# A change to a kernel

A Trainium2 kernel in raw Bass. Each change is traced through the code before it is run; then its result is given, and at the end why.

## The inputs

From the reference program:

~~~python
D_MODEL = 1024
BATCH = 1
SEQ = 512
DEPTH = 2
A_HEADS = 4
A_HEAD_DIM = 256
A_WIDTH = A_HEADS * A_HEAD_DIM
A_CHUNK = 64
CONV_WIDTH = 4
B_GROUPS = 4
B_GROUP_DIM = 256
B_WIDTH = B_GROUPS * B_GROUP_DIM
POOL_WINDOWS = (2, 4, 8, 16)
C_HEADS = 16
C_HEAD_DIM = 64
C_WIDTH = C_HEADS * C_HEAD_DIM
KV_RANK = 256
IDX_HEADS = 4
IDX_DIM = 64
TOP_K_MAX = 256
Q_BLOCK = 128
NUM_BUCKETS = 32
MAX_DISTANCE = 128
EPS = 1e-6
N_EVEN = (DEPTH + 1) // 2
N_ODD = DEPTH // 2
EVEN_SPLITS = (A_WIDTH, A_WIDTH, A_WIDTH, A_WIDTH, A_WIDTH, 2 * A_HEADS, B_WIDTH, B_WIDTH)
EVEN_IN = sum(EVEN_SPLITS)
ODD_SPLITS = (C_WIDTH, KV_RANK, IDX_HEADS * IDX_DIM, IDX_DIM, IDX_HEADS, C_WIDTH)
ODD_IN = sum(ODD_SPLITS)
N_MIXERS = 2
N_HEADS = 16
HEAD_DIM = 64
ATTN_WIDTH = N_HEADS * HEAD_DIM
A_KV_HEADS = 2
A_WINDOW = 128
B_KV_HEADS = 2
CMP_BLOCK = 32
CMP_STRIDE = 16
CMP_HIDDEN = 256
SEL_BLOCK = 64
SEL_TOPK = 16
SEL_LOCAL = 2
B_WINDOW = 512
REL_BUCKETS = 32
REL_MAX_DIST = 1024
def setup_inputs(seed=0):
    out = dict(first_inputs(seed))
    for name, value in second_inputs(seed + 1).items():
        if name != "x":
            out[name + "_2"] = value
    return out
def setup_inputs(seed=0):
    import zlib
    import numpy as np
    out = dict(_drawn_inputs(seed))
    spreads = {}
    factors = {'e_g_head': 5.278,
     'e_s_pool': 6.232,
     'o_norm': 4.941,
     'o_g_kv': 8.0,
     'o_g_q': 8.0,
     'o_g_k': 8.0,
     'attn_norm_2': 6.037,
     'a_b_qkv_2': 24.584,
     'a_sinks_2': 64.0,
     'a_b_o_2': 22.432,
     'b_cmp_pos_2': 200.0,
     'rel_table_2': 4.307,
     'ffn_norm_2': 8.0,
     'ffn_w_gu_2': 3.24,
     'ffn_w_down_2': 3.22,
     'b_w_in_2': 8.0,
     'b_cmp_w1_2': 8.0,
     'b_cmp_w2_2': 8.0,
     'b_w_o_2': 8.0}
    for name, (base, spread) in spreads.items():
        noise = np.random.default_rng([zlib.crc32(name.encode()), seed]).standard_normal(out[name].shape)
        drawn = base * np.exp(spread * noise) if base else spread * noise
        out[name] = jnp.asarray(drawn.astype(out[name].dtype))
    for name, factor in factors.items():
        out[name] = (out[name] * factor).astype(out[name].dtype)
    return out
~~~

## The kernel

This version passes the check below. Parts that the changes do not touch are left out, as marked.

~~~python
import math
from contextlib import ExitStack
import numpy as np
import concourse.bass as bass
from concourse import mybir
F32 = mybir.dt.float32
F32R = mybir.dt.float32r
ALU = mybir.AluOpType
ACT = mybir.ActivationFunctionType
AX_X = mybir.AxisListType.X
P = 128
SEQ = 512
DM = 1024
MT = DM // P
QT = SEQ // P
# ... lines 16 to 20 left out
HD = 64
NH = 16
TOPK = 128
DFF = 2816
NCMP = 31
# ... lines 26 to 31 left out
BIAS_L = 640
# ... lines 33 to 35 left out
SUM_BANK = 3
class Signal:
    def __init__(self, sem, base):
        self.sem = sem
        self.base = base
    def at(self, n):
        return n + self.base
    def advance(self, n):
        self.base += n
    def take(self, n):
        view = Signal(self.sem, self.base)
        self.base += n
        return view
class Stage:
    def on_sp(self, sp):
        pass
# ... lines 52 to 73 left out
    def __init__(self, slot, blocks, loads, need, units):
        self.slot, self.blocks, self.loads, self.need, self.units = slot, blocks, loads, need, units
class Dense(Stage):
    def __init__(self, k, name, x_hi, x_lo, steps, ready=None, readers=None, scale=None, beside=(), spread=None, evicted=None):
        self.k, self.name, self.x_hi, self.x_lo, self.steps = k, name, x_hi, x_lo, steps
        self.ready, self.scale, self.beside, self.spread, self.evicted = ready, scale, beside, spread, evicted
# ... lines 80 to 82 left out
        self.sizes, self.together, self.first, self.last = spec["sizes"], spec["together"], spec["first"], spec["last"]
# ... lines 84 to 90 left out
    def done(self, n=None, steps=None):
        k = self.k
        if n is None:
            n = self.tiles - 1
        before = k.tile_steps[self.tile0 + n][0]
        return CREDIT + before + (len(self.steps(n)) if steps is None else steps)
# ... lines 97 to 105 left out
        before, _, units = k.tile_steps[self.tile0 + n]
        summed, evac = k.sig("tile_summed"), k.sig("tile_steps")
        for i, (engine, step) in enumerate(self.steps(n)):
# ... lines 109 to 181 left out
    def __init__(self, k, added):
        self.k, self.added = k, added
        self.summed, self.var = k.sig("norm_summed").take(1), k.sig("norm_var").take(1)
        self.std, self.inv = k.sig("norm_std").take(1), k.sig("norm_inv").take(1)
# ... lines 186 to 201 left out
    def __init__(self, k, at):
        self.k, self.at = k, at
        self.made, self.added = k.sig("squares_made").take(MT), k.sig("squares_added").take(MT - 1)
# ... lines 205 to 207 left out
        k, evac = self.k, self.k.sig("tile_steps")
# ... lines 209 to 221 left out
    def __init__(self, k, n, src, hi, lo):
        self.k, self.n, self.src, self.hi, self.lo = k, n, src, hi, lo
        self.high, self.low = k.sig("x_high").take(n), k.sig("x_low").take(n)
# ... lines 225 to 235 left out
    def __init__(self, k, name, pairs, waits=()):
        self.k, self.pairs, self.waits = k, pairs, waits
        self.landed = k.sig(name).take(16 * len(pairs))
    def on_sp(self, sp):
        for dst, src in self.pairs:
            sp.dma_start(dst, src, allow_slow_non_contiguous=True).then_inc(self.landed.sem, 16)
    def wait(self, eng):
        eng.wait_ge(self.landed.sem, self.landed.at(16 * len(self.pairs)))
# ... lines 244 to 250 left out
    def __init__(self, k, xin, arrived):
        self.k, self.xin, self.arrived = k, xin, arrived
        self.turned, self.kept = k.sig("x_turned").take(MT), k.sig("x_kept").take(MT)
        self.high, self.low = k.sig("x_high").take(MT), k.sig("x_low").take(MT)
        self.made, self.added = k.sig("squares_made").take(MT), k.sig("squares_added").take(MT - 1)
# ... lines 256 to 304 left out
    def __init__(self, k, tab, hot, vec, inputs):
        self.k, self.tab, self.hot, self.vec, self.inputs = k, tab, hot, vec, inputs
        self.made, self.kept = k.sig("bias_made").take(3), k.sig("bias_kept").take(6)
# ... lines 308 to 330 left out
    def __init__(self, k, u, win, cnt, pooled, made, loads):
        self.k, self.u, self.win, self.cnt, self.pooled, self.made, self.loads = k, u, win, cnt, pooled, made, loads
    def pool(self, pool, n):
        if n == 0:
            pool.wait_ge(self.k.sig("tile_steps").sem, self.made)
# ... lines 336 to 338 left out
    def __init__(self, k, index, top):
        self.k, self.index, self.top = k, index, top
        self.found, self.marked = k.sig("idx_found").take(MT * 3), k.sig("idx_marked").take(MT * 3)
# ... lines 342 to 349 left out
class Arrived(Stage):
    def __init__(self, loads):
        self.loads = loads
    def on_sp(self, sp):
        self.loads.wait(sp)
class After(Stage):
    def __init__(self, k, dense):
# ... lines 357 to 362 stand in the diff
        self.made = k.sig("window_bias").take(2)
    def on_dve(self, dve):
        self.loads.wait(dve)
        self.k.nc.vector.tensor_scalar(self.bqs, self.bq, -HD ** -0.5, None, ALU.mult).then_inc(self.made.sem, 1)
        self.k.nc.vector.tensor_scalar(self.sink, self.sink, -1.0, None, ALU.mult).then_inc(self.made.sem, 1)
    def on_act(self, act):
        act.wait_ge(self.made.sem, self.made.at(2))
class Latent(Stage):
    def __init__(self, k, ckv, gain, hi, lo):
        self.k, self.ckv, self.gain, self.hi, self.lo = k, ckv, gain, hi, lo
        self.squared, self.summed = k.sig("latent_squared").take(2), k.sig("latent_summed").take(1)
        self.root, self.scaled = k.sig("latent_root").take(3), k.sig("latent_scaled").take(2)
        self.high, self.low = k.sig("x_high").take(2), k.sig("x_low").take(2)
# ... lines 376 to 407 left out
class Kernel:
# ... lines 409 to 412 left out
        self.banks = ctx.enter_context(nc.psum_tensor("banks", [P, 8, 512], F32))
        self.ps = [self.banks[:, i, :] for i in range(8)]
# ... lines 415 to 418 left out
        self.tile_steps = []
    def place(self, name, shape, dt, at):
        self.stage_n += 1
        return self.nc.alloc_sbuf_tensor_at(f"{name}_{self.stage_n}", shape, dt, offset=at)
    def sb(self, ctx, name, shape, dt=F32):
        at = self.room_used
# ... lines 425 to 430 left out
    def sig(self, name):
        if name not in self.signals:
            credit = CREDIT if name in CREDITED else 0
            self.signals[name] = Signal(self.ctx.enter_context(self.nc.semaphore(name)), credit)
        return self.signals[name]
    def block(self):
        return self.nc.Block(no_gpsimd_drain=True)
# ... lines 438 to 440 left out
            def _(sp):
                for stage in stages:
                    stage.on_sp(sp)
            @block.scalar
            def _(act):
                for stage in stages:
                    stage.on_act(act)
            @block.tensor
            def _(pe):
                for stage in stages:
                    stage.on_pe(pe)
            @block.vector
            def _(dve):
                for stage in stages:
                    stage.on_dve(dve)
            @block.gpsimd
            def _(pool):
                for stage in stages:
                    stage.on_pool(pool)
    def load(self, pairs):
        loads = Loads(self, "small_loads", pairs)
        with self.block() as block:
            @block.sync
            def _(sp):
                loads.on_sp(sp)
                loads.wait(sp)
    def turn(self, tiles, src, dst):
        nc, turned, kept = self.nc, self.sig("tile_turned"), self.sig("tile_kept")
        with self.block() as block:
            @block.tensor
            def _(pe):
                for m in range(tiles):
                    pe.wait_ge(kept.sem, kept.at(m - 1))
                    for t in range(4):
                        ins = nc.tensor.transpose(self.banks[:, m % 2, t * P:(t + 1) * P], src(m, t), self.ident[:, :])
                    ins.then_inc(turned.sem, 1)
            @block.vector
            def _(dve):
                for m in range(tiles):
                    dve.wait_ge(turned.sem, turned.at(m + 1))
                    nc.vector.tensor_copy(dst(m), self.ps[m % 2][:, :].rearrange("p (t c) -> p t c", t=4)).then_inc(kept.sem, 1)
        turned.advance(tiles)
        kept.advance(tiles)
    def norm_heads(self, x, heads, width, member, spread, gain, scaled_gain=None, scale=None):
# ... lines 485 to 494 left out
            def _(act):
                for m in range(MT):
                    act.wait_ge(summed.sem, summed.at(m - 1))
                    nc.scalar.activation(sq[:, m % 2, :], x[:, m, :], ACT.Square).then_inc(squared.sem, 1)
                act.wait_ge(root.sem, root.at(1))
                nc.scalar.activation(rs[:, 0, :], rs[:, 0, :], ACT.Sqrt).then_inc(root.sem, 1)
# ... lines 501 to 591 left out
        for to, src in chunk.loads:
# ... lines 593 to 610 left out
    def keep(self, dst, scale=None):
# ... lines 612 to 635 left out
        self.scale = lambda: RowScale(self, squares.all_added())
        self.stream_ready = lambda pe, m: pe.wait_ge(self.sig("tile_steps").sem, dense.done(m))
# ... lines 638 to 642 left out
        self.ident = tensor("ident", [P, P])
# ... lines 644 to 648 left out
        self.xs_at = self.room_used
# ... lines 650 to 660 left out
            def _(pool):
                for n in CREDITED:
                    pool.sem_inc(self.signals[n].sem, CREDIT)
                nc.gpsimd.memset(self.ones[:, :], 1.0).then_inc(started, 1)
                pool.wait_ge(started, 1)
# ... lines 666 to 729 left out
            def gate(n):
                return [("dve", lambda ps: nc.vector.tensor_tensor(tmp[:, n % 2, :], ps, rb, ALU.mult)),
                        ("act", lambda ps: nc.scalar.activation(tmp[:, n % 2, :], tmp[:, n % 2, :], ACT.Silu)),
                        ("dve", lambda ps: nc.vector.scalar_tensor_tensor(yb[:, n, :], yb[:, n, :], spool[:, n:n + 1],
                                                                          tmp[:, n % 2, :], ALU.mult, ALU.mult))]
            self.fuse(Dense(self, "e_zb", xh, xl, gate, spread=(0, (8, 8))))
            with ExitStack() as c2:
                vt = self.sb(c2, "vt", [P, QT, DM])
# ... lines 738 to 742 left out
                    gi = self.sb(c3, "gates", [4, 2, 512])
# ... lines 744 to 784 left out
            def _(dve):
                nc.vector.tensor_scalar(ap, ap, -1.0, None, ALU.mult).then_inc(negated.sem, 1)
    def clear(self, ap):
        nc, cleared = self.nc, self.sig("cleared")
        with self.block() as block:
            @block.vector
            def _(dve):
                nc.vector.memset(ap, 0.0).then_inc(cleared.sem, 1)
    def pool(self, pool, u, win, cnt, pooled):
        nc, step = self.nc, self.sig("pool_step")
# ... lines 795 to 813 left out
        nc, mixed, kept = self.nc, self.sig("pool_mixed"), self.sig("pool_kept")
# ... lines 815 to 826 left out
            def _(act):
                for m in range(MT):
                    act.wait_ge(mixed.sem, m + 1)
                    nc.scalar.activation(yb[:, m, :], self.ps[m % 2][:, :], ACT.Copy).then_inc(kept.sem, 1)
# ... lines 831 to 837 left out
        t0, t1, F, a, M, m, one, em = [rowsT[:, k, :] for k in range(8)]
# ... lines 839 to 869 left out
            def _(pe):
                pe.wait_ge(row.sem, 8)
                for t in range(4):
                    ins = nc.tensor.transpose(self.ps[0][:, 4 * t:4 * t + 4], a[:, t * P:(t + 1) * P], self.ident[0:4, 0:4])
                ins.then_inc(colsum.sem, 1)
            @block.sync
            def _(sp):
                sp.wait_ge(row.sem, 12)
                sp.dma_start(scratch[0], M).then_inc(stored.sem, 16)
                sp.dma_start(scratch[1], em).then_inc(stored.sem, 16)
                sp.wait_ge(stored.sem, 32)
    def recall(self, c, qk, vt, acol, ha):
        nc, scratch = self.nc, self.d["s_rows"]
        spread, floors = self.sig("gate_rows_spread"), self.sig("gate_floors_spread")
        kh = self.sb(c, "kh", [P, 2, 512])
        vh = self.sb(c, "vh", [P, QT, 256])
        W = self.sb(c, "Wst", [P, QT, 512])
# ... lines 887 to 892 left out
        scores, gaps, decays = self.sig("mem_scores"), self.sig("mem_gaps"), self.sig("mem_decays")
        weighed, masked = self.sig("mem_weighed"), self.sig("mem_masked")
        read, tail = self.sig("mem_read"), self.sig("mem_tail")
        with self.block() as block:
# ... lines 897 to 942 left out
            def _(pool):
                with pool.Fori(0, 4) as h:
                    for s in range(QT):
                        pool.wait_ge(weighed.sem, h * 4 + (s + 1 + CREDIT))
                        nc.gpsimd.tensor_tensor(W[:, s, 0:P], W[:, s, 0:P], tri[:, :], ALU.mult).then_inc(masked.sem, 1)
            @block.tensor
            def _(pe):
                with pe.Fori(0, 4) as h:
                    pe.wait_ge(k_staged.sem, h + (1 + CREDIT))
                    for s in range(QT):
# ... lines 953 to 957 left out
                        ins.then_inc(scores.sem, 1)
# ... lines 959 to 961 left out
                    for o, lhs in ((4, None), (2, 0), (3, 1)):
                        for s in range(QT):
                            n, t = 512 - s * P, s * P
                            st = self.ones[:, :] if lhs is None else vh[:, s, lhs * P:(lhs + 1) * P]
                            ins = nc.tensor.matmul(self.ps[o][:, t:512], st, W[:, s, 0:n], start=(s == 0),
                                                   stop=(s == QT - 1))
                        ins.then_inc(read.sem, 1)
    def spread_bias(self, act, a, heads):
        first, n = heads
        if (a, first) == (0, 0):
            act.wait_ge(self.sig("bias_spread").sem, 16)
# ... lines 973 to 979 stand in the diff
        TURN, MIX, FINISH = 3, 4, 5
        sg = self.sig
        landed = [sg("att_bias0"), sg("att_bias1")]
        scores, logits = sg("att_scores"), sg("att_logits")
        probs, dens = sg("att_probs"), sg("att_dens")
# ... lines 985 to 999 stand in the diff
            block = c.enter_context(self.block())
            def S(s, x):
                return self.banks[:, 2 * (s % 2) + x, :]
            def O(s):
                return self.banks[:, 7, 0:P]
# ... lines 1005 to 1015 stand in the diff
                                  ap=[[BIAS_L - 1, P], [P * BIAS_L, 2], [1, n_bias]])
                    sp.dma_start(bias[:, m % 2], src).then_inc(landed[m % 2].sem, 16)
            @block.tensor
            def _(pe):
                def score(s):
                    m, t, e = steps[s]
                    k0, nk, _ = keys(t)
                    pe.wait_ge(logits.sem, logits.at((s - 1) * 2))
# ... lines 1024 to 1027 left out
                    for x in range(2):
                        r = slice(64 * x, 64 * x + 64)
                        ins = nc.tensor.matmul(S(s, x)[:, 0:nk], q[r, m, t * P:(t + 1) * P], k(e, m, x)[r, k0:k0 + nk],
                                               start=not masked, stop=True)
                    ins.then_inc(scores.sem, 1)
# ... lines 1033 to 1041 left out
                def mix(s):
# ... lines 1043 to 1045 left out
                    pe.wait_ge(kept.sem, kept.at(s + 1))
                    last = len(blocks) - 1
                    for b, (kb, r) in enumerate(blocks):
                        for x in range(2):
                            ins = nc.tensor.matmul(O(s)[64 * x:64 * x + 64, :], v(e, m, x, kb, r),
                                                   turned_of[s % 2][0:r, (2 * b + x) * P:(2 * b + x + 1) * P],
                                                   start=(b == 0), stop=(b == last))
                    ins.then_inc(mixed.sem, 1)
                for s in range(NS + FINISH):
                    if s < NS:
                        score(s)
                    if 0 <= s - TURN < NS:
                        turn(s - TURN)
                    if 0 <= s - MIX < NS:
                        mix(s - MIX)
            @block.vector
            def _(dve):
                def logit(s):
                    m, t, e = steps[s]
# ... lines 1065 to 1071 stand in the diff
                        nc.vector.tensor_copy(pr[:, :, 0], sink[:, 2 * m:2 * m + 2])
                    dve.wait_ge(scores.sem, scores.at(s + 1))
                    for x in range(2):
                        first = -CUT if sink is None else sink[:, 2 * m + x:2 * m + x + 1]
                        nc.vector.tensor_tensor_reduce(out=pr[:, x, pad:pad + nk], in0=S(s, x)[:, 0:nk], in1=b[:, x, :],
                                                       scale=1.0, scalar=first, op0=ALU.add, op1=ALU.min,
                                                       accum_out=st[:, s % 4, 0, x:x + 1]).then_inc(logits.sem, 1)
                def share(s):
                    dve.wait_ge(probs.sem, probs.at((s + 1) * 2))
                    nc.vector.reciprocal(st[:, s % 4, 2, :], st[:, s % 4, 1, :]).then_inc(dens.sem, 1)
                def finish(s):
                    m, t, e = steps[s]
                    o = out[:, m, t * P:(t + 1) * P]
                    dve.wait_ge(mixed.sem, mixed.at(s + 1))
                    if add:
                        nc.vector.tensor_tensor(o, O(s), o, ALU.add).then_inc(outs.sem, 1)
                    elif times is not None:
                        nc.vector.tensor_tensor(o, O(s), times[:, m, t * P:(t + 1) * P], ALU.mult).then_inc(outs.sem, 1)
# ... lines 1090 to 1111 left out
            def _(act):
                def exp(s):
                    nk = keys(steps[s][1])[1]
                    act.wait_ge(logits.sem, logits.at((s + 1) * 2))
                    for x in range(2):
                        pr = probs_of[s % 4][:, x, 0:pad + nk]
                        nc.scalar.activation(pr, pr, ACT.Exp, bias=st[:, s % 4, 0, x:x + 1], scale=-1.0,
                                             accum_out=st[:, s % 4, 1, x:x + 1]).then_inc(probs.sem, 1)
                def keep(s):
                    blocks = keys(steps[s][1])[2]
                    r, w = blocks[0][1], 2 * P * len(blocks)
                    act.wait_ge(mixed.sem, mixed.at(s - 1))
                    act.wait_ge(turned.sem, turned.at(s + 1))
                    nc.scalar.activation(turned_of[s % 2][0:r, 0:w], T[s % 2][0:r, 0:w], ACT.Copy).then_inc(kept.sem, 1)
                for s in range(NS + FINISH):
                    if s < NS:
# ... lines 1128 to 1135 stand in the diff
    @staticmethod
    def causal(t):
        return 0, (t + 1) * P, [(b, P) for b in range(t + 1)]
    def odd(self):
        nc, d = self.nc, self.d
        hi, lo = self.xs_hi, self.xs_lo
        xh, xl = (lambda k: hi[:, k, :]), (lambda k: lo[:, k, :])
        rb = self.rb[:, :]
        with ExitStack() as c2:
            qT = self.sb(c2, "qT", [P, MT, 512])
            kT = self.sb(c2, "kT", [P, MT, 512])
            vt = self.sb(c2, "vt2", [P, QT, DM])
# ... lines 1148 to 1244 left out
        nc, done = self.nc, self.sig("idx_masked")
# ... lines 1246 to 1256 left out
        split = Split(self, MT, lambda m: self.oT[:, m, :], lambda m: o_hi[:, m, :], lambda m: o_lo[:, m, :])
# ... lines 1258 to 1263 left out
        small = self.win_small
# ... lines 1265 to 1302 left out
    def feed_forward(self, layer, c):
# ... lines 1304 to 1306 left out
        T = DFF // P
# ... lines 1308 to 1319 left out
        gu = Dense(self, f"ff_gu{layer}", lambda k: hi[:, k, :], lambda k: lo[:, k, :], steps, ready=self.stream_ready,
                   scale=self.scale())
        ready = lambda pe, k: pe.wait_ge(self.sig("tile_steps").sem, gu.done(2 * k + 1))
        return gu, self.residual(f"ff_down{layer}", lambda k: a_hi[:, k, :], lambda k: a_lo[:, k, :], 3 if layer == 0 else 6, ready)
    def sparse(self):
# ... lines 1325 to 1327 left out
        rb = self.rb[:, :]
        with ExitStack() as c:
            split, oh, ol = self.split_out(c)
            a_out = self.residual("a_out", oh, ol, 4, split.ready, bias=self.win_small[:, 11:19])
        with ExitStack() as c:
            gu, down = self.feed_forward(0, c)
        with ExitStack() as c2:
            qT = self.sb(c2, "qT_s", [P, MT, 512])
# ... lines 1336 to 1343 stand in the diff
                w2 = self.sb(c3, "cmp_w2", [P, 2, 2, P])
                pos = self.sb(c3, "cmp_pos", [P, 2, 16])
                cT = self.sb(c3, "cmpT", [P, 2, 2, 512])
                vF = self.sb(c3, "vF_s", [P, 3, 512])
                w2d = d["b_cmp_w2_2"][0].rearrange("s (m p) c -> s p m c", p=P)
                loads = Loads(self, "compress_loads", [(seen[:, :], d["c_seen"])] + [pair for s in range(2) for pair in (
                    (pos[:, s], d["b_cmp_pos_2"][0, s].rearrange("(j e) c -> (e c) j", e=2)),
                    (w1[:, s], d["b_cmp_w1_2"][0, s].rearrange("(j p) c -> p j c", p=P)),
# ... lines 1352 to 1354 left out
                def rest_steps(n):
                    t = tmp[:, n % 2, :]
                    if n >= 4:
                        out = [("dve", lambda ps: nc.vector.tensor_tensor(vF[:, n - 4, :], ps, rb, ALU.mult))]
                        if n == 6:
                            out.append(("act", lambda ps: nc.scalar.activation(vF[:, 2, :], vF[:, 2, :], ACT.Sigmoid)))
                        return out
                    def part(g, to):
                        return ("act", lambda ps: nc.scalar.activation(both[n][64 * to:64 * to + 64, g, :],
                                                                       t[64 * g:64 * g + 64, :], ACT.Copy))
                    return [("dve", lambda ps: nc.vector.tensor_tensor(t, ps, rb, ALU.mult))] + [
                        part(g, to) for g in range(2) for to in range(2)]
# ... lines 1367 to 1426 stand in the diff
                nc.vector.tensor_scalar(a0, a0, 0.044715, 1.0, ALU.mult, ALU.add).then_inc(step.sem, 1)
                dve.wait_ge(step.sem, 3)
# ... lines 1429 to 1459 stand in the diff
        final = self.scale()
        gained = self.sig("final_scaled").take(MT)
        with ExitStack() as c:
            y = self.sb(c, "y", [P, MT, 512])
            tok = self.sb(c, "tok", [P, QT, DM])
            with self.block() as block:
                @block.tensor
                def _(pe):
                    final.pe(pe)
                @block.scalar
                def _(act):
                    final.act(act)
                @block.vector
                def _(dve):
                    final.dve(dve)
                    for m in range(MT):
                        nc.vector.scalar_tensor_tensor(y[:, m, :], self.hT[:, m, :], self.gains[:, 6, m:m + 1], self.rb[:, :],
                                                       ALU.mult, ALU.mult).then_inc(gained.sem, 1)
# ... lines 1478 to 1480 left out
                def _(sp):
                    sp.dma_start(out[0].rearrange("(t p) c -> p t c", p=P), tok[:, :, :]).then_inc(stored.sem, 16)
                    sp.wait_ge(stored.sem, 16)
# ... lines 1484 to 1489 left out
            k.oT = k.sb(c, "oT", [P, MT, 512])
# ... lines 1491 to 1509 left out
    pos = np.arange(SEQ)
# ... lines 1511 to 1526 left out
def kernel(**inputs):
# ... lines 1528 to 1532 left out
    dram = {n: nc.dram_tensor(f"in_{n}", a.shape, F32, kind="ExternalInput").ap() for n, a in arrays.items()}
    dram["s_rows"] = nc.dram_tensor("s_rows", (2, 4, 512), F32, kind="Internal").ap()
    dram["s_bias"] = nc.dram_tensor("s_bias", (3, NH, BIAS_L), F32, kind="Internal").ap()
    dram["s_skew"] = nc.dram_tensor("s_skew", (3, NH, P, BIAS_L), F32, kind="Internal").ap()
# ... lines 1537 to 1540 left out
~~~

## The check

Each version is built for the chip and then run in the instruction-level simulator with its race detector on. The run must end, and the outputs must be finite and agree with the reference within bounds. A version can fail by a data race, a semaphore race, a deadlock, NaN or inf, wrong values, a read of memory that it has not written, or a refusal by the build. The simulator fills memory that was never written with NaN and refuses most reads of bytes that still belong to an earlier tile.

## Change 1, to the kernel above

~~~diff
--- before.py
+++ after.py
@@ -357,6 +357,20 @@
         self.k, self.dense = k, dense
     def on_sp(self, sp):
         sp.wait_ge(self.k.sig("tile_steps").sem, self.dense.done())
+class HeadBias(Stage):
+    def __init__(self, k, table, bias, last):
+        self.k, self.table, self.bias, self.last = k, table, bias, last
+        self.landed = k.sig("head_bias").take(16 * 4)
+    def on_sp(self, sp):
+        k = self.k
+        sp.wait_ge(k.sig("bias_spread").sem, 16 * (1 + 2 * 3))
+        sp.wait_ge(k.sig("tile_steps").sem, self.last.done())
+        for g in range(4):
+            src = bass.AP(tensor=k.d["s_skew"].tensor, offset=(self.table * NH + 4 * g) * P * BIAS_L + 127,
+                          ap=[[BIAS_L - 1, P], [P * BIAS_L, 4], [1, 512]])
+            sp.dma_start(self.bias[:, 4 * g:4 * g + 4, :], src).then_inc(self.landed.sem, 16)
+    def wait(self, eng):
+        eng.wait_ge(self.landed.sem, self.landed.at(16 * 4))
 class WindowBias(Stage):
     def __init__(self, k, loads, bq, bqs, sink):
         self.k, self.loads, self.bq, self.bqs, self.sink = k, loads, bq, bqs, sink
@@ -973,7 +987,7 @@
         src = bass.AP(tensor=self.d["s_bias"].tensor, offset=(a * NH + first) * BIAS_L, ap=[[BIAS_L, n], [0, P], [1, BIAS_L]])
         act.dma_start(self.d["s_skew"][a, first:first + n], src).then_inc(self.sig("bias_spread").sem, 16)
     def attention(self, q, k, v, keys, n_bias, table, out, add=False, times=None, mask=None, sink=None, gate=None,
-                  bias_at=None, branches=1):
+                  branches=1, bias_all=None):
         nc = self.nc
         steps = [(m, t, e) for m in range(MT) for e in range(branches) for t in (3, 1, 2, 0)]
         NS = len(steps)
@@ -985,15 +999,19 @@
         ready, turned, kept, mixed = sg("att_ready"), sg("att_turned"), sg("att_kept"), sg("att_mixed")
         outs = sg("att_outs")
         pad = 0 if sink is None else 1
-        bias = self.place("bias", [P, 2, 2, n_bias], F32, self.xs_at)
         with ExitStack() as c:
             n = self.stage_n
             self.stage_n += 1
             big, small = 1024 + 2 * pad, 512 + 2 * pad
-            prob = self.place("prob", [P, 2, big + small], F32, self.xs_at + 8192)
+            if bias_all is None:
+                bias = self.place("bias", [P, 2, 2, n_bias], F32, self.xs_at)
+                prob = self.place("prob", [P, 2, big + small], F32, self.xs_at + 8192)
+                pT = self.place("pT", [P, 1024 + 512], F32, self.xs_at + 22528)
+            else:
+                prob = self.sb(c, "prob", [P, 2, big + small])
+                pT = self.sb(c, "pT", [P, 1024 + 512])
             probs_of = [prob[:, 0, 0:big], prob[:, 0, big:], prob[:, 1, 0:big], prob[:, 1, big:]]
             probs_of = [ap.rearrange("p (x n) -> p x n", x=2) for ap in probs_of]
-            pT = self.place("pT", [P, 1024 + 512], F32, self.xs_at + 22528)
             turned_of = [pT[:, 0:1024], pT[:, 1024:1536]]
             st = self.sb(c, f"stat{n}", [P, 4, 3, 2])
             T = [self.banks[:, 4:6, :].rearrange("p a b -> p (a b)"), self.banks[:, 6, :]]
@@ -1005,11 +1023,14 @@
             def bias_of(s):
                 m, t, e = steps[s]
                 nk = keys(t)[1]
-                return bias[:, m % 2, :, n_bias - nk:n_bias] if bias_at is None else bias[:, m % 2, :, bias_at(t, nk)]
+                if bias_all is not None:
+                    return bias_all[:, 2 * m:2 * m + 2, n_bias - nk:n_bias]
+                return bias[:, m % 2, :, n_bias - nk:n_bias]
             @block.sync
             def _(sp):
-                sp.wait_ge(sg("bias_spread").sem, 16 * (1 + 2 * 3))
-                for m in range(MT):
+                if bias_all is None:
+                    sp.wait_ge(sg("bias_spread").sem, 16 * (1 + 2 * 3))
+                for m in range(MT if bias_all is None else 0):
                     if m >= 2:
                         sp.wait_ge(logits.sem, logits.at(8 * branches * (m - 1)))
                     src = bass.AP(tensor=self.d["s_skew"].tensor, offset=(table * NH + 2 * m) * P * BIAS_L + 127 + 512 - n_bias,
@@ -1065,7 +1086,7 @@
                     nk = keys(t)[1]
                     pr = probs_of[s % 4]
                     b = bias_of(s)
-                    if (t, e) == (steps[0][1], 0):
+                    if bias_all is None and (t, e) == (steps[0][1], 0):
                         dve.wait_ge(landed[m % 2].sem, landed[m % 2].at((m // 2 + 1) * 16))
                     dve.wait_ge(turned.sem, turned.at(s - 3))
                     if sink is not None:
@@ -1128,8 +1149,9 @@
                         exp(s)
                     if 0 <= s - TURN < NS:
                         keep(s - TURN)
-        for sgn in landed:
-            sgn.advance(16 * (MT // 2))
+        if bias_all is None:
+            for sgn in landed:
+                sgn.advance(16 * (MT // 2))
         for sgn, k_ in ((logits, 2), (probs, 2), (ready, 2), (dens, 1), (scores, 1), (turned, 1), (kept, 1), (mixed, 1),
                         (outs, 1)):
             sgn.advance(NS * k_)
@@ -1336,8 +1358,8 @@
             kT = self.sb(c2, "kT_s", [P, 2, 2, 512])
             vt = self.sb(c2, "vt_s", [P, 2, QT, P])
             gt = self.sb(c2, "gt_s", [P, QT, P])
-            kcT = self.sb(c2, "kcT", [P, 2, 32])
-            vc = self.sb(c2, "vc", [32, 2, HD])
+            kb = self.sb(c2, "key_blocks", [P, 2, 64])
+            vb = self.sb(c2, "value_blocks", [P, 2, P])
             seen = self.sb(c2, "seen", [P, 1])
             with ExitStack() as c3:
                 w1 = self.sb(c3, "cmp_w1", [P, 2, 16, 256])
@@ -1367,60 +1389,62 @@
                 b_q = Dense(self, "b_q", xh, xl, self.keep(lambda n: qT[:, n, :], -HD ** -0.5), ready=self.stream_ready,
                             scale=self.scale())
                 b_rest = Dense(self, "b_rest", xh, xl, rest_steps)
-                self.fuse(split, a_out, gu, down, b_q, After(self, down), loads, b_rest, Arrived(loads))
-                outs = [vt[:, 0], vt[:, 1], gt[:, :, :]]
-                self.turn(3, lambda m, t: vF[:, m, t * P:(t + 1) * P], lambda m: outs[m])
-                self.compress(c3, cT, w1, w2, pos, kcT, vc)
-            self.scale_rows(gt[:, 0, :], seen)
+                bias_all = self.place("bias_all", [P, NH, 512], F32, self.xs_at)
+                whole = HeadBias(self, 2, bias_all, b_rest)
+                self.fuse(split, a_out, gu, down, b_q, After(self, down), loads, b_rest, Arrived(loads), whole)
+                self.compress(c3, cT, w1, w2, pos, kb, vb, vF, [vt[:, 0], vt[:, 1], gt[:, :, :]], seen)
             gate = lambda g: lambda e, m, x, t: gt[:, t, 80 + 3 * (2 * m + x) + g:81 + 3 * (2 * m + x) + g]
-            def cmp_keys(t):
-                n = 8 * t + 7
-                return 0, n, [(0, n)]
-            self.attention(qT, lambda e, m, x: kcT[:, m // 4, :], lambda e, m, x, b, r: vc[0:r, m // 4, :], cmp_keys, 512, 2, self.oT,
-                           gate=gate(0),
-                           bias_at=lambda t, nk: slice(415 - P * t, 416 - P * t + 16 * (nk - 1), 16))
+            self.compressed(qT, kb, vb, gt, bias_all, whole)
             gates = lambda e, m, x, t: gate(1 + e)(e, m, x, t)
             self.attention(qT, lambda e, m, x: kT[:, e, m // 4, :],
                            lambda e, m, x, b, r: vt[0:r, e, b, (m // 4) * HD:(m // 4 + 1) * HD], self.causal, 512, 2, self.oT,
-                           add=True, gate=gates, branches=2)
+                           add=True, gate=gates, branches=2, bias_all=bias_all)
         with ExitStack() as c:
             split, oh, ol = self.split_out(c)
             b_out = self.residual("b_out", oh, ol, 5, split.ready)
         with ExitStack() as c:
             gu, down = self.feed_forward(1, c)
             self.fuse(split, b_out, gu, down)
-    def scale_rows(self, gt, seen):
-        nc, done = self.nc, self.sig("rows_scaled")
+    def compress(self, c, cT, w1, w2, pos, kb, vb, vF, turned_to, seen):
+        nc = self.nc
+        N = 64
+        blk = self.sb(c, "cmp_blk", [P, 2, 16, N])
+        hid = self.sb(c, "cmp_hid", [P, 256])
+        arg = self.sb(c, "cmp_arg", [P, 256])
+        hidT = self.sb(c, "cmp_hidT", [P, 2, P])
+        wide = self.sb(c, "cmp_wide", [P, 2, 2, 4, 32])
+        cleared, built = self.sig("cmp_cleared"), [self.sig("cmp_built0"), self.sig("cmp_built1")]
+        made, step = self.sig("cmp_made"), self.sig("cmp_step")
+        second, turned, put = self.sig("cmp_second"), self.sig("cmp_turned"), self.sig("cmp_put")
+        rows_turned, widened = self.sig("cmp_rows_turned"), self.sig("cmp_widened")
+        h0, a0 = hid[:, :], arg[:, :]
+        H, K2, V2 = self.ps[3][:, 0:256], self.ps[5][:, 0:64], self.ps[6][:, 0:128]
+        HT = self.ps[4][:, 0:256].rearrange("p (m n) -> p m n", m=2)
+        def build(eng, s):
+            for half in range(2):
+                r = slice(64 * half, 64 * half + 64)
+                for h in range(2):
+                    x = cT[r, s, h, :].rearrange("p (b j e) -> p e j b", j=8, e=2)
+                    for b in range(2):
+                        ins = eng.tensor_tensor(
+                            blk[r, s, 8 * b:8 * b + 8, 32 * h:32 * h + NCMP], x[:, half, :, b:b + NCMP],
+                            pos[r, s, 8 * b:8 * b + 8].rearrange("p (j a) -> p j a", a=1).broadcast_to([64, 8, NCMP]),
+                            ALU.add)
+            ins.then_inc(built[s].sem, 1)
         with self.block() as block:
+            @block.gpsimd
+            def _(pool):
+                nc.gpsimd.memset(blk[:, :, :, NCMP:32], 0.0).then_inc(cleared.sem, 1)
+                nc.gpsimd.memset(blk[:, :, :, 32 + NCMP:64], 0.0).then_inc(cleared.sem, 1)
+                nc.gpsimd.memset(kb[:, :, :], 0.0).then_inc(cleared.sem, 1)
+                nc.gpsimd.memset(vb[:, :, :], 0.0).then_inc(cleared.sem, 1)
+                pool.wait_ge(cleared.sem, 4)
+                build(nc.gpsimd, 1)
             @block.vector
             def _(dve):
-                g = gt[:, 80:128].rearrange("p (h g) -> p h g", g=3)[:, :, 0]
-                nc.vector.tensor_scalar(g, g, seen[:, 0:1], None, ALU.mult).then_inc(done.sem, 1)
-    def compress(self, c, cT, w1, w2, pos, kcT, vc):
-        nc = self.nc
-        N = 2 * NCMP
-        blk = self.sb(c, "cmp_blk", [P, 2, 16, N])
-        hid = self.sb(c, "cmp_hid", [P, 2, 2 * N])
-        arg = self.sb(c, "cmp_arg", [P, 2, 2 * N])
-        built, made, step = self.sig("cmp_built"), self.sig("cmp_made"), self.sig("cmp_step")
-        second = self.sig("cmp_second")
-        h0, a0 = hid[:, :, :], arg[:, :, :]
-        with self.block() as block:
-            @block.vector
-            def _(dve):
-                for s in range(2):
-                    for half in range(2):
-                        r = slice(64 * half, 64 * half + 64)
-                        for h in range(2):
-                            x = cT[r, s, h, :].rearrange("p (b j e) -> p e j b", j=8, e=2)
-                            for b in range(2):
-                                ins = nc.vector.tensor_tensor(
-                                    blk[r, s, 8 * b:8 * b + 8, NCMP * h:NCMP * (h + 1)], x[:, half, :, b:b + NCMP],
-                                    pos[r, s, 8 * b:8 * b + 8].rearrange("p (j a) -> p j a", a=1).broadcast_to([64, 8, NCMP]),
-                                    ALU.add)
-                    ins.then_inc(built.sem, 1)
-                dve.wait_ge(made.sem, 2)
-                nc.vector.tensor_copy(h0, self.banks[:, 0:2, 0:2 * N]).then_inc(step.sem, 1)
+                build(nc.vector, 0)
+                dve.wait_ge(made.sem, 1)
+                nc.vector.tensor_copy(h0, H).then_inc(step.sem, 1)
                 dve.wait_ge(step.sem, 1)
                 nc.vector.tensor_tensor(a0, h0, h0, ALU.mult).then_inc(step.sem, 1)
                 dve.wait_ge(step.sem, 2)
@@ -1429,31 +1453,177 @@
                 nc.vector.tensor_tensor(a0, a0, h0, ALU.mult).then_inc(step.sem, 1)
                 dve.wait_ge(step.sem, 5)
                 nc.vector.tensor_tensor(h0, a0, h0, ALU.mult).then_inc(step.sem, 1)
-                dve.wait_ge(second.sem, 1)
-                nc.vector.tensor_copy(kcT[:, :, 0:NCMP], self.ps[2][:, 0:N].rearrange("p (h n) -> p h n", h=2))
-                nc.vector.tensor_copy(vc[0:NCMP, :, :], self.ps[3][0:NCMP, 0:2 * HD].rearrange("p (h n) -> p h n", h=2))
+                dve.wait_ge(turned.sem, 1)
+                nc.vector.tensor_copy(hidT[:, :, :], HT).then_inc(widened.sem, 1)
+                dve.wait_ge(widened.sem, 1)
+                for m in range(2):
+                    src = hidT[:, m, 64:128].rearrange("p (h a n) -> p h a n", h=2, a=1).broadcast_to([P, 2, 4, 32])
+                    ins = nc.vector.tensor_copy(wide[:, m], src)
+                ins.then_inc(widened.sem, 1)
+                dve.wait_ge(second.sem, 2)
+                dve.wait_ge(cleared.sem, 4)
+                for j in range(4):
+                    x = j % 2
+                    nc.vector.tensor_copy(vb[32 * j:32 * j + 32, :, 64 * x:64 * x + 64],
+                                          V2[32 * j:32 * j + 32, :].rearrange("p (g d) -> p g d", g=2))
+                dve.wait_ge(put.sem, 3)
+                g = turned_to[2][:, 0, 80:128].rearrange("p (h g) -> p h g", g=3)[:, :, 0]
+                nc.vector.tensor_scalar(g, g, seen[:, 0:1], None, ALU.mult)
             @block.scalar
             def _(act):
+                for i in range(3):
+                    act.wait_ge(rows_turned.sem, i + 1)
+                    nc.scalar.activation(turned_to[i], self.ps[i].rearrange("p (t c) -> p t c", t=4), ACT.Copy).then_inc(put.sem, 1)
                 act.wait_ge(step.sem, 4)
                 nc.scalar.activation(a0, a0, ACT.Sigmoid, scale=2 * math.sqrt(2 / math.pi)).then_inc(step.sem, 1)
+                act.wait_ge(second.sem, 1)
+                act.wait_ge(cleared.sem, 4)
+                for x in range(2):
+                    nc.scalar.activation(kb[64 * x:64 * x + 64, :, 32 * x:32 * x + 32],
+                                         K2[64 * x:64 * x + 64, :].rearrange("p (g n) -> p g n", g=2), ACT.Copy)
             @block.tensor
             def _(pe):
+                for i in range(3):
+                    for t in range(4):
+                        ins = nc.tensor.transpose(self.ps[i][:, t * P:(t + 1) * P], vF[:, i, t * P:(t + 1) * P], self.ident[:, :])
+                    ins.then_inc(rows_turned.sem, 1)
+                pe.wait_ge(cleared.sem, 4)
                 for s in range(2):
-                    pe.wait_ge(built.sem, s + 1)
-                    for m in range(2):
-                        for j in range(16):
-                            ins = nc.tensor.matmul(self.ps[s][:, m * N:(m + 1) * N], w1[:, s, j, m * P:(m + 1) * P],
-                                                   blk[:, s, j, :], start=(j == 0), stop=(j == 15))
-                    ins.then_inc(made.sem, 1)
+                    pe.wait_ge(built[s].sem, 1)
+                for j in range(16):
+                    for s in range(2):
+                        ins = nc.tensor.matmul(H[64 * s:64 * s + 64, :], blk[:, s, j, :], w1[:, s, j, :], start=(j == 0), stop=(j == 15))
+                ins.then_inc(made.sem, 1)
                 pe.wait_ge(step.sem, 6)
                 for m in range(2):
-                    nc.tensor.matmul(self.ps[2][:, 0:N], w2[:, 0, m, :], hid[:, 0, m * N:(m + 1) * N], start=(m == 0), stop=(m == 1))
+                    ins = nc.tensor.transpose(HT[:, m, :], hid[:, m * P:(m + 1) * P], self.ident[:, :])
+                ins.then_inc(turned.sem, 1)
+                pe.wait_ge(widened.sem, 1)
+                for m in range(2):
+                    ins = nc.tensor.matmul(K2, w2[:, 0, m, :], hidT[:, m, 0:64], start=(m == 0), stop=(m == 1))
+                ins.then_inc(second.sem, 1)
+                pe.wait_ge(widened.sem, 2)
                 for h in range(2):
                     for m in range(2):
-                        ins = nc.tensor.matmul(self.ps[3][0:NCMP, HD * h:HD * (h + 1)],
-                                               hid[:, 1, m * N + NCMP * h:m * N + NCMP * (h + 1)], w2[:, 1, m, 0:HD],
-                                               start=(m == 0), stop=(m == 1))
+                        ins = nc.tensor.matmul(V2[:, HD * h:HD * (h + 1)], wide[:, m, h].rearrange("p a n -> p (a n)"),
+                                               w2[:, 1, m, 0:HD], start=(m == 0), stop=(m == 1))
                 ins.then_inc(second.sem, 1)
+    def compressed(self, q, kb, vb, gt, bias, whole):
+        nc = self.nc
+        scores, logit = self.sig("few_scores"), self.sig("few_logit")
+        probs, share, kept, turned = self.sig("few_probs"), self.sig("few_share"), self.sig("few_kept"), self.sig("few_turned")
+        mixed, outs, cleared = self.sig("few_mixed"), self.sig("few_outs"), self.sig("few_cleared")
+        order = (0, 1, 2, 3)
+        with ExitStack() as c:
+            prob = self.sb(c, "few_prob", [P, QT, 512])
+            pT = self.sb(c, "few_pT", [P, 2, 512])
+            st = self.sb(c, "few_stat", [P, QT, 3, NH])
+            block = c.enter_context(self.block())
+            def count(t):
+                return 8 * t + 7
+            def heads(ap, t):
+                return ap.rearrange("p (h n) -> p h n", n=32)[:, :, 0:count(t)]
+            def spread(ap, t):
+                return ap.rearrange("p (h a) -> p h a", a=1).broadcast_to([P, NH, count(t)])
+            @block.gpsimd
+            def _(pool):
+                for t in order:
+                    nc.gpsimd.memset(prob[:, t, :], 0.0).then_inc(cleared.sem, 1)
+            @block.tensor
+            def _(pe):
+                def score(t):
+                    for m in range(MT):
+                        ins = nc.tensor.matmul(self.ps[t][:, 64 * m:64 * m + 64], q[:, m, t * P:(t + 1) * P], kb[:, m // 4, :],
+                                               start=True, stop=True)
+                    ins.then_inc(scores.sem, 1)
+                def turn(t):
+                    pe.wait_ge(share.sem, 4 * t + 4)
+                    if t >= 2:
+                        pe.wait_ge(kept.sem, t - 1)
+                    for b in range(4):
+                        ins = nc.tensor.transpose(self.ps[4 + t % 2][:, b * P:(b + 1) * P], prob[:, t, b * P:(b + 1) * P],
+                                                  self.ident[:, :])
+                    ins.then_inc(turned.sem, 1)
+                def mix(t):
+                    pe.wait_ge(kept.sem, t + 1)
+                    if t >= 1:
+                        pe.wait_ge(outs.sem, 2 * t)
+                    for m in range(MT):
+                        x, b = m % 2, m // 2
+                        r = slice(64 * x, 64 * x + 64)
+                        ins = nc.tensor.matmul(self.ps[6 + x][:, b * P:(b + 1) * P], vb[r, m // 4, :],
+                                               pT[r, t % 2, b * P:(b + 1) * P], start=True, stop=True)
+                    ins.then_inc(mixed.sem, 1)
+                score(0)
+                score(1)
+                score(2)
+                turn(0)
+                score(3)
+                mix(0)
+                for t in (1, 2, 3):
+                    turn(t)
+                    mix(t)
+            @block.vector
+            def _(dve):
+                def logits(t):
+                    n = count(t)
+                    at = 415 - P * t
+                    dve.wait_ge(scores.sem, t + 1)
+                    dve.wait_ge(cleared.sem, t + 1)
+                    nc.vector.tensor_tensor(heads(prob[:, t, :], t), heads(self.ps[t], t),
+                                            bias[:, :, at:at + 1 + 16 * (n - 1):16], ALU.add).then_inc(logit.sem, 1)
+                    dve.wait_ge(logit.sem, 3 * t + 1)
+                    nc.vector.tensor_reduce(st[:, t, 0, :], heads(prob[:, t, :], t), AX_X, ALU.min).then_inc(logit.sem, 1)
+                    dve.wait_ge(logit.sem, 3 * t + 2)
+                    nc.vector.tensor_tensor(heads(prob[:, t, :], t), heads(prob[:, t, :], t), spread(st[:, t, 0, :], t),
+                                            ALU.subtract).then_inc(logit.sem, 1)
+                def shares(t):
+                    dve.wait_ge(probs.sem, t + 1)
+                    nc.vector.tensor_reduce(st[:, t, 1, :], heads(prob[:, t, :], t), AX_X, ALU.add).then_inc(share.sem, 1)
+                    dve.wait_ge(share.sem, 4 * t + 1)
+                    nc.vector.reciprocal(st[:, t, 2, :], st[:, t, 1, :]).then_inc(share.sem, 1)
+                    dve.wait_ge(share.sem, 4 * t + 2)
+                    gate = gt[:, t, 80:128].rearrange("p (h g) -> p h g", g=3)[:, :, 0]
+                    nc.vector.tensor_tensor(st[:, t, 2, :], st[:, t, 2, :], gate, ALU.mult).then_inc(share.sem, 1)
+                    dve.wait_ge(share.sem, 4 * t + 3)
+                    nc.vector.tensor_tensor(heads(prob[:, t, :], t), heads(prob[:, t, :], t), spread(st[:, t, 2, :], t),
+                                            ALU.mult).then_inc(share.sem, 1)
+                whole.wait(dve)
+                logits(0)
+                logits(1)
+                shares(0)
+                logits(2)
+                shares(1)
+                logits(3)
+                shares(2)
+                shares(3)
+            @block.scalar
+            def _(act):
+                def exp(t):
+                    act.wait_ge(logit.sem, 3 * t + 3)
+                    nc.scalar.activation(heads(prob[:, t, :], t), heads(prob[:, t, :], t), ACT.Exp, scale=-1.0).then_inc(probs.sem, 1)
+                def keep(t):
+                    act.wait_ge(turned.sem, t + 1)
+                    if t >= 2:
+                        act.wait_ge(mixed.sem, t - 1)
+                    nc.scalar.activation(pT[:, t % 2, :], self.ps[4 + t % 2], ACT.Copy).then_inc(kept.sem, 1)
+                def out(t):
+                    act.wait_ge(mixed.sem, t + 1)
+                    for x in range(2):
+                        nc.scalar.activation(self.oT[:, x::2, t * P:(t + 1) * P], self.ps[6 + x].rearrange("p (b c) -> p b c", b=4),
+                                             ACT.Copy).then_inc(outs.sem, 1)
+                exp(0)
+                exp(1)
+                keep(0)
+                exp(2)
+                out(0)
+                keep(1)
+                exp(3)
+                out(1)
+                keep(2)
+                out(2)
+                keep(3)
+                out(3)
     def finish(self, out):
         nc = self.nc
         stored = self.sig("stored")
~~~

### Trace

1. Inventory, in diff order.
 - `HeadBias`: a new stage; SP issues four DMAs of [128,4,512] into `bias_all`, semaphore `head_bias`.
 - `attention`: `bias_at` goes and `bias_all` comes; `prob` and `pT` move to `self.sb` in that mode, and the bias loads and `landed` waits are skipped.
 - `sparse`: `kb` [P,2,64], `vb` [P,2,128], `bias_all` at `xs_at`; `turn` and `scale_rows` move into `compress`.
 - `compress`: GpSimd does half the build; hidden rows are turned; banks 0-6; new `cmp_*` semaphores.
 - `compressed`: a new routine, banks 0-7, `few_*` semaphores.

2. `HeadBias` source. For g=3 the heads are 12..15. The largest index within a head is 127+127*639+511 = 81791, below 128*640 = 81920. With `n_bias`=512 the old offset `127 + 512 - n_bias` is also 127. The offset is right.

3. Does the DMA overwrite `xs` while `b_rest` reads it? `sp.wait_ge(k.sig("tile_steps").sem, self.last.done())` waits for the last evacuation of the last dense stage in the fuse, and that evacuation follows its matmuls. `bias_all` takes 16*512*4 = 32768 bytes. `xs_hi` and `xs_lo`, at [P,8,512] of four bytes, would take 16384 each, also 32768. Their allocation is left out; the old code already reached 22528+6144 = 28672 there.

4. Who waits for the load? `whole.wait(dve)` waits for 64, the full sum of four DMAs, so a partial mix cannot meet it. Later `attention` reads `bias_all` only on DVE, after that wait on the same queue. The removed `bias_spread` wait is present in the stage with the same 112. The removed `landed` wait is replaced by this one, and `landed` is not advanced in that mode, which agrees.

5. Space. The `c3` scope grows by blk 256, hid and arg 64 together, hidT 1024, wide 2048, plus kb/vb 768: about 4 KiB. Attention gains 12288+6144 bytes, but after `c3` with w1 (32768), cT (8192), vF (6144) and blk (8192) has closed, so it lies under that peak. The total cannot be formed from the printed lines.

6. Build in `compress`. For h=0 the columns are 0..30, for h=1 32..62. The memsets fill 31 and 63. DVE writes s=0 while Pool clears its column 31: the elements interleave, but none is shared. Pool waits `cleared` 4, then builds s=1. PE waits `cleared` 4 and both `built` semaphores, one per engine, so increments cannot substitute for each other. Does Pool's last instruction, on partitions 64-127, cover the earlier one on 0-63? The Trainium skill's GPSIMD page states that completion needs all eight cores, and each core takes instructions in its own order. Covered.

7. First layer. `H[64*s:64*s+64]` receives [128,64]^T @ [128,256] for j=0..15, with s=0 and s=1 interleaved in bank 3. Does the second `start` clear the first group's bits? The groups lie in quadrants 0-1 and 2-3, and the Trainium skill's PSUM page makes groups in different quadrants of a bank independent. The count is 256 fp32, within a bank.

8. Gelu chain. `step` goes 1,2,3,4 on DVE, 5 on ACT, 6 on DVE; each wait matches. Rows 31, 63, 95 and 127 are zero times weights, so they stay finite and zero. PE turns `hid` into bank 4; DVE copies to `hidT` (`widened` 1) and fills `wide` for m=0,1 (`widened` 2). The source broadcasts [P,2,1,32] to [P,2,4,32].

9. Second layer. K2 is [128,64] with columns 32g+n. ACT puts rows 64x.. into `kb[..., 32x:32x+32]`, after `second` 1 and `cleared` 4. V2 row 32j+n holds value n for every j, and `vb[32*j.., :, 64*x..]` has x=j%2. Every byte of kb and vb is cleared or written before a read. The h=1 `start` clears bits for h=0, whose group is finished; its data remain.

10. Rows. PE transposes vF into banks 0,1,2; ACT copies and raises `put` to 3; DVE waits `put` 3 before scaling the gate row. The old pairs `turn` and `scale_rows` are thereby ordered. DVE holds banks 3, 4, 6 and ACT 0-2, 5: no collision.

11. Scores in `compressed`. Column 64m+32x+n is head 2m+x, through block-diagonal kb. For t=0, count=7, at=415, stop 512; for t=3, count=31, at=31, stop 31+1+480=512. Both fit. The addition has only one PSUM input. `prob` is cleared by Pool first (`cleared` t+1), so columns beyond count stay zero. Exp of -(x-min) is the old weight up to its common shift. A wholly masked row gives a positive sum as long as the mask is finite; the mask constant is left out. The passing code divided by such a row's sum before a zero gate.

12. Counters. `logit` reaches 3t+1,3t+2,3t+3 in the order t=0..3; `share` reaches 4t+4; both are raised by DVE alone. exp(t) waits 3t+3, turn(t) waits 4t+4. No read is early.

13. Deadlock check. PE: s0,s1,s2,turn0,s3,mix0,turn1,mix1,turn2,mix2,turn3,mix3. DVE: L0,L1,S0,L2,S1,L3,S2,S3. ACT: e0,e1,k0,e2,o0,k1,e3,o1,k2,o2,k3,o3. turn0 needs S0, which needs e0. k0 frees mix0, and s3 precedes it. o0 needs mix0; k1 needs turn1, then S1, then e1. mix1 needs k1 and `outs` 2. e3 needs L3, with scores 4 already given. k2 needs turn2 (`share` 12, e2) and `mixed` 1. The last: mix3 needs `kept` 4 and `outs` 6, and o2 precedes k3. The chain ends.

14. Reuse. turn(2) rewrites bank 4 after `kept` 1; turn(3) rewrites bank 5 after `kept` 2. keep(2) rewrites pT slot 0 after `mixed` 1. mix(t) waits `outs` 2t before banks 6 and 7. Row tiles x=0 and x=1 write banks 6 and 7 separately, so two row tiles never share a bank.

15. Mapping of mix. Block b holds heads 4b..4b+3; partitions 64x.. are heads 2m and 2m+1 for m=2b+x. `vb[r]` sends the inner parity to output rows 0-63 or 64-127. ACT stores bank 6+x at `oT[:, x::2]`, four values of m. The layout equals the old one, and `add=True` then reads oT after the block ends.

16. Operands. GpSimd touches only SBUF. The body of `sb` is left out. It gives no fault in print.

17. Weighing. No fault follows from the printed lines. The riskiest access is the DMA into `xs` beside `b_rest`, closed by `self.last.done()`; next is the interleaved clear and build of `blk`, closed by disjoint columns and PE's `cleared` and `built` waits. The forecast is a pass, with residue in unseen allocation and builder signatures.

Verdict before the run: it passes the check (chance of passing: 80 in 100).

### Result

The version passed the check. It also gave the right result on a Trainium2 chip.

## Why change 1 passed

A near version failed with a data race:

~~~text
RaceCondition: Serialization hazard (Pool instruction with Q7 core 4 writing SBUF partitions 64-79 then Pool instruction with Q7 core 0 writing SBUF partitions 64-79): the earlier instruction is Pool instruction #220 and engine Pool is only synchronized with Pool instructions through #218 when the current instruction issues; two Q7 cores both reading, or both writing, the same 16 SBUF partitions at the same time can corrupt data and hang the Pool engine (seen on trn2 hardware). Make the Pool engine wait for the earlier instruction's completion before it issues the current one.
Earlier instruction:
[cut]
~~~

From that version to this one (the hunks that bear on the fault; 2 others are left out):

~~~diff
--- before.py
+++ after.py
@@ -1435,9 +1435,10 @@
             @block.gpsimd
             def _(pool):
-                nc.gpsimd.memset(blk[:, :, :, NCMP:32], 0.0)
+                nc.gpsimd.memset(blk[:, :, :, NCMP:32], 0.0).then_inc(cleared.sem, 1)
                 nc.gpsimd.memset(blk[:, :, :, 32 + NCMP:64], 0.0).then_inc(cleared.sem, 1)
+                nc.gpsimd.memset(kb[:, :, :], 0.0).then_inc(cleared.sem, 1)
+                nc.gpsimd.memset(vb[:, :, :], 0.0).then_inc(cleared.sem, 1)
+                pool.wait_ge(cleared.sem, 4)
                 build(nc.gpsimd, 1)
-                nc.gpsimd.memset(kb[:, :, :], 0.0)
-                nc.gpsimd.memset(vb[:, :, :], 0.0).then_inc(cleared.sem, 1)
             @block.vector
             def _(dve):
@@ -1454,15 +1455,17 @@
                 nc.vector.tensor_tensor(h0, a0, h0, ALU.mult).then_inc(step.sem, 1)
                 dve.wait_ge(turned.sem, 1)
+                nc.vector.tensor_copy(hidT[:, :, :], HT).then_inc(widened.sem, 1)
+                dve.wait_ge(widened.sem, 1)
                 for m in range(2):
-                    src = HT[:, m, 64:128].rearrange("p (h a n) -> p h a n", h=2, a=1).broadcast_to([P, 2, 4, 32])
+                    src = hidT[:, m, 64:128].rearrange("p (h a n) -> p h a n", h=2, a=1).broadcast_to([P, 2, 4, 32])
                     ins = nc.vector.tensor_copy(wide[:, m], src)
-                ins.then_inc(put.sem, 1)
+                ins.then_inc(widened.sem, 1)
                 dve.wait_ge(second.sem, 2)
-                dve.wait_ge(cleared.sem, 2)
+                dve.wait_ge(cleared.sem, 4)
                 for j in range(4):
                     x = j % 2
                     nc.vector.tensor_copy(vb[32 * j:32 * j + 32, :, 64 * x:64 * x + 64],
                                           V2[32 * j:32 * j + 32, :].rearrange("p (g d) -> p g d", g=2))
-                dve.wait_ge(put.sem, 5)
+                dve.wait_ge(put.sem, 3)
                 g = turned_to[2][:, 0, 80:128].rearrange("p (h g) -> p h g", g=3)[:, :, 0]
                 nc.vector.tensor_scalar(g, g, seen[:, 0:1], None, ALU.mult)
@@ -1474,9 +1477,6 @@
                 act.wait_ge(step.sem, 4)
                 nc.scalar.activation(a0, a0, ACT.Sigmoid, scale=2 * math.sqrt(2 / math.pi)).then_inc(step.sem, 1)
-                act.wait_ge(turned.sem, 1)
-                act.wait_ge(put.sem, 3)
-                nc.scalar.activation(hidT[:, :, :], HT[:, :, 0:64], ACT.Copy).then_inc(put.sem, 1)
                 act.wait_ge(second.sem, 1)
-                act.wait_ge(cleared.sem, 2)
+                act.wait_ge(cleared.sem, 4)
                 for x in range(2):
                     nc.scalar.activation(kb[64 * x:64 * x + 64, :, 32 * x:32 * x + 32],
@@ -1488,5 +1488,5 @@
                         ins = nc.tensor.transpose(self.ps[i][:, t * P:(t + 1) * P], vF[:, i, t * P:(t + 1) * P], self.ident[:, :])
                     ins.then_inc(rows_turned.sem, 1)
-                pe.wait_ge(cleared.sem, 1)
+                pe.wait_ge(cleared.sem, 4)
                 for s in range(2):
                     pe.wait_ge(built[s].sem, 1)
~~~

The easiest place to break was the Pool queue in `compress`. The memsets of `blk`, `kb` and `vb` start at partition 0, so core 4 writes partitions 64-79. In `build(nc.gpsimd, 1)`, the `half == 1` adds start at partition 64, so core 0 writes 64-79. The rule is the message's: two cores both reading, or both writing, the same 16 partitions can corrupt data or hang Pool unless Pool waits for the earlier instruction. Disjoint columns give no protection. The Trainium skill's GPSIMD page agrees that consecutive Pool instructions are no barrier between cores.

The near version ran two `blk` memsets and then `build`, with no Pool wait between them. The message reports core 4, then core 0, with #220 unsynchronized. The pair is likely the second `blk` memset and a `half == 1` add. Its `kb` and `vb` memsets followed `build`, giving the opposite order, core 0 then core 4, also without a wait.

Here all four memsets come first, each raises `cleared`, and `pool.wait_ge(cleared.sem, 4)` stands before `build`. Inside `build`, both halves use cores 0-3 on separate partitions, so none overlap.

The near version also let ACT and DVE both read `HT` in bank 4 after `turned`, with nothing ordering the two. The message does not show this. Here only DVE reads it.

The trace in hindsight. The forecast was right, but the decisive hazard was never tested. Step 6 notes "Pool waits `cleared` 4, then builds s=1" and asks only whether the last instruction's completion covers the earlier ones, not which core writes 64-79.

Step 17 is false for the Pool pair: "closed by disjoint columns and PE's `cleared` and `built` waits". The near version had those columns and PE waits on both semaphores, yet raced; Pool's own wait on 4 closes it.

Recounted and correct: index 81791, 32768 bytes, `bias_spread` 112, `head_bias` 64, slice stop 512, and the `few_*` chain. Step 10's bank split holds.

The pass settles doubts left on omitted lines: the allocation behind steps 3 and 5, the mask in step 11 and the body of `sb` in step 16.

To carry over. When GpSimd instructions with different start partitions touch the same 16 partitions in one block, map cores from each start partition and require a Pool wait between them, even where the columns are disjoint.
